# A change to a kernel

A Trainium2 kernel in raw Bass. Each change is traced through the code before it is run; then its result is given, and at the end why.

## The inputs

From the reference program:

~~~python
D_MODEL = 1024
BATCH = 1
SEQ = 256
DEPTH = 2
N_MEM = 256
HEAD_DIM = 64
N_MEM_HEADS = 4
MEM_WIDTH = N_MEM_HEADS * HEAD_DIM
CONV_WIDTH = D_MODEL - MEM_WIDTH
CONV_K = 3
N_Q_HEADS = CONV_WIDTH // HEAD_DIM
N_KV_HEADS = 4
GROUP = N_Q_HEADS // N_KV_HEADS
Q_WIDTH = N_Q_HEADS * HEAD_DIM
KV_WIDTH = N_KV_HEADS * HEAD_DIM
A_PROJ = 3 * CONV_WIDTH + MEM_WIDTH
B_PROJ = Q_WIDTH + MEM_WIDTH
WINDOW = 128
BLOCK = 128
REL_BUCKETS = 32
REL_MAX_DIST = 128
D_FF = ((8 * D_MODEL + 3 * 256 - 1) // (3 * 256)) * 256
N_A = DEPTH // 2
N_B = DEPTH - N_A
EPS = 1e-5
N_MIXERS = 2
N_ML_LAYERS = (DEPTH + 1) // 2
N_NSA_LAYERS = DEPTH // 2
RMS_EPS = 1e-6
LN_EPS = 1e-6
NEG_INF = -1e30
ML_INNER = 2 * D_MODEL
ML_HEADS = 4
ML_DH = ML_INNER // ML_HEADS
ML_CONV = 4
ML_QKV_BLK = 4
ML_NBLK = ML_INNER // ML_QKV_BLK
ML_CHUNK = 64
NSA_HEADS = 16
NSA_GROUPS = 4
NSA_HPG = NSA_HEADS // NSA_GROUPS
NSA_DK = 64
NSA_DV = 64
NSA_INNER = NSA_HEADS * NSA_DV
ROPE_DIM = NSA_DK // 4
def setup_inputs(seed=0):
    out = dict(first_inputs(seed))
    for name, value in second_inputs(seed + 1).items():
        if name != "x":
            out[name + "_2"] = value
    return out
def setup_inputs(seed=0):
    import zlib
    import numpy as np
    out = dict(_drawn_inputs(seed))
    spreads = {}
    factors = {'kv_norm': 3.934,
     'b_sinks': 6.75,
     'mem_norm': 7.967,
     'ml_conv_b_2': 3.077,
     'ml_ln_w_2': 5.395,
     'ml_skip_2': 8.0,
     'nsa_norm_2': 8.0,
     'nsa_b_gate_2': 8.0,
     'nsa_cmp_pe_2': 4.659,
     'final_norm_2': 2.957}
    for name, (base, spread) in spreads.items():
        noise = np.random.default_rng([zlib.crc32(name.encode()), seed]).standard_normal(out[name].shape)
        drawn = base * np.exp(spread * noise) if base else spread * noise
        out[name] = __import__('jax').numpy.asarray(drawn.astype(out[name].dtype))
    for name, factor in factors.items():
        out[name] = (out[name] * factor).astype(out[name].dtype)
    return out
~~~

## The kernel

This version passes the check below. Parts that the changes do not touch are left out, as marked.

~~~python
from contextlib import ExitStack
import numpy as np
import concourse.bass as bass
from concourse import mybir
F32 = mybir.dt.float32
F32R = mybir.dt.float32r
ALU = mybir.AluOpType
ACT = mybir.ActivationFunctionType
AX_X = mybir.AxisListType.X
P = 128
T = 256
D = 1024
KC = D // P
HD = 64
# ... lines 15 to 21 left out
ML_HEADS = 4
ML_CH = 16
ML_SCALE = 512 ** -0.5
NCMP = 15
RING = 6
RAW = 3
AHEAD = 4
# ... lines 29 to 38 left out
        self.u, self.n, self.bank, self.free = u, n, bank, free
_units = 0
_chunks = []
def _plan(entries, banks):
    global _units
    out = {}
    for i, e in enumerate(entries):
        if e[0] == "out":
            out[e] = _units
            _units += 1
            continue
        bank = banks[len(out) % len(banks)] if isinstance(banks, list) else banks(e)
        last = [c.n for c in _chunks if c.bank == bank]
        c = Chunk(_units, len(_chunks), bank, last[-1] + 1 if last else 0)
        _chunks.append(c)
        out[e] = c
        _units += 2 if e[0] in ("V", "vs", "vw") else 1
    return out
def _trip(j):
    return [("u", j), ("b", j), ("c", j)]
A_PRE = [("qm", 0), ("qm", 1)] + _trip(0) + [("K", 0, 0), ("K", 0, 1), ("V", 0)]
A_FILL = [_trip(1), [("K", 1, 0), ("K", 1, 1)], _trip(2), [("V", 1)], _trip(3), _trip(4), _trip(5)]
B_PRE = [("K", 0), ("K", 1), ("V", 0), ("q", 0), ("q", 1)]
B_FILL = [[("q", i // 2 + 2)] if i % 2 == 1 else [] for i in range(12)]
N_PRE = [("kc", 0), ("kc", 1), ("vc", 0), ("vc", 1), ("ks", 0), ("ks", 1), ("kw", 0), ("kw", 1), ("vs",), ("vw",),
# ... lines 64 to 68 left out
OUT_ORDER = [("out", k) for k in range(KC)]
# ... lines 70 to 75 left out
PA = _plan(A_PRE + _flat(A_FILL), [1, 3, 7])
PA_OUT = _plan(OUT_ORDER, [])
PF0 = _plan(FFN_ORDER, _ffn_bank)
PB = _plan(B_PRE + _flat(B_FILL), [1, 3, 7])
PB_OUT = _plan(OUT_ORDER, [])
PF1 = _plan(FFN_ORDER, _ffn_bank)
# ... lines 82 to 85 left out
    if kind == "x":
        return 4 + c % 3
    return (3, 7)[c - Z_LATE] if c in Z_EARLY else 5 + c if c < 2 else (5, 3)[c % 2]
# ... lines 89 to 100 stand in the diff
DRAIN = 5
OUT_FROM = {0: 7, 4: 17, 20: 17}
Y_A_SLOTS = [0, 1, 2, 3, 6, 4, 5, 7]
# ... lines 104 to 108 left out
Y_OF_PAIR = [Y_A_SLOTS.index(6), Y_A_SLOTS.index(7)] + [Y_B + i for i in range(8)] + [Y_N + i for i in range(8)]
# ... lines 110 to 120 left out
def build(nc, xT, memT, stream, cols_d, ident_d, causal_d, bias_d, swamask_d, rope_d, perm_d, sel_d, bd_d, wif_d,
          gatew_d, w1_d, w2_d, out):
    with ExitStack() as ctx:
        def sem(name):
            return ctx.enter_context(nc.semaphore(name))
# ... lines 126 to 148 left out
        Rm = own("Rm", [P, T])
        std = own("std", [P, T])
        cols = own("cols", [P, NCOLS])
        ident = own("ident", [P, P])
        ones = own("ones", [P, P])
        causal = own("causal", [P, P])
        rope = own("rope", [P, 2, T])
        perm = own("perm", [P, P])
        sel4 = own("sel4", [4, 4, P])
        w2 = own("w2", [P, 2, HD])
# ... lines 159 to 174 left out
        E = region(16384)
        F = region(12 * 384 * 4)
# ... lines 177 to 180 left out
        gatew = place("gatew", E + 13824, [P, KC, 48])
# ... lines 182 to 197 left out
        biasm = place("biasm", F, [P, 12, 384])
        swamask = place("swamask", Dr + 4096, [P, 384])
# ... lines 200 to 230 left out
        blk = place("blk", F, [P, 2, 16, 4, NCMP])
# ... lines 232 to 240 left out
        h1 = place("h1", E + 11264, [P, 2, 4 * NCMP])
        n_y = place("n_y", E + 11776, [P, T])
        n_e = place("n_e", E + 12800, [P, 2, T])
        kcmp = place("kcmp", E + 14848, [P, 2, NCMP])
        vcmp = place("vcmp", E + 14976, [NCMP, 4, HD])
        ps = ctx.enter_context(nc.psum_tensor("ps", [P, 8, 512], F32))
        def col(name, i=0, n=1, rows=slice(0, P)):
            if name == "final1*ml":
                return gain2[:, i:i + 1]
            a = COLS[name][0] + i
# ... lines 251 to 257 stand in the diff
        proj_taken = sem("proj_taken")
        consts_set = sem("consts_set")
        sq_summed, rt_ready, coef_ready, probs2_ready = (
            sem("sq_summed"), sem("rt_ready"), sem("coef_ready"), sem("probs2_ready"))
        sq_added = sem("sq_added")
        q_cos = sem("q_cos")
        gain2_ready, ms_ready = sem("gain2_ready"), sem("ms_ready")
        x_ready, sq_ready, sumsq_ready, std_ready, rms_ready = (
            sem("x_ready"), sem("sq_ready"), sem("sumsq_ready"), sem("std_ready"), sem("rms_ready"))
        hi_ready, lo_ready = sem("hi_ready"), sem("lo_ready")
        rrow_turned, rcol_ready = sem("rrow_turned"), sem("rcol_ready")
        silu_ready, prod_ready, yhi_ready, y_ready = (
            sem("silu_ready"), sem("prod_ready"), sem("yhi_ready"), sem("y_ready"))
        bias_ready = sem("bias_ready")
        scores_ready, rowmax_ready, exp_ready, probs_ready, turned, pT_copied, pT2_copied, head_out = (
            sem("scores_ready"), sem("rowmax_ready"), sem("exp_ready"), sem("probs_ready"), sem("turned"),
            sem("pT_copied"), sem("pT2_copied"), sem("head_out"))
        conv_ready, xconv_ready, qk_ready, qk_copied, vT_ready, vT_copied, vt_ready, vt_copied = (
            sem("conv_ready"), sem("xconv_ready"), sem("qk_ready"), sem("qk_copied"), sem("vT_ready"),
            sem("vT_copied"), sem("vt_ready"), sem("vt_copied"))
        gsum_ready, g_negabs, g_exp, g_ln, g_ready, g_m, g_em_ready, g_turned, gcol_ready = (
            sem("gsum_ready"), sem("g_negabs"), sem("g_exp"), sem("g_ln"), sem("g_ready"), sem("g_m"),
            sem("g_em_ready"), sem("g_turned"), sem("gcol_ready"))
        mS, mB, m_e, m_w, m_mask, m_em, m_s, m_num, m_den, m_sq, m_var, m_v, m_std, m_done, v_centred = (
            sem(n) for n in ("mS", "mB", "m_e", "m_w", "m_mask", "m_em", "m_s", "m_num", "m_den", "m_sq", "m_var",
                             "m_v", "m_std", "m_done", "v_centred"))
        q_turned, q_roped, gw_ready, cols_landed = (
            sem("q_turned"), sem("q_roped"), sem("gw_ready"), sem("cols_landed"))
        glog_ready, gexp_ready, gates_ready, glog_done = (
            sem("glog_ready"), sem("gexp_ready"), sem("gates_ready"), sem("glog_done"))
        blk_ready, h1_sum, h1_ready, cmp_sum, cmp_ready = (
            sem("blk_ready"), sem("h1_sum"), sem("h1_ready"), sem("cmp_sum"), sem("cmp_ready"))
        acc_done, z_exp, z_den, z_inv, z_silu = (sem(n) for n in ("acc_done", "z_exp", "z_den", "z_inv", "z_silu"))
        dve_chain, act_chain = sem("dve_chain"), sem("act_chain")
        out_stored = sem("out_stored")
        def z_of(c):
            return zlo[:, c, :] if c < 8 else zhi[:, c - 8, :]
        NEEDS = {}
        for c in range(2):
            NEEDS["mem", 0, c] = PA["K", 0, 1].n + 1
# ... lines 298 to 300 left out
        for c in range(8):
            NEEDS["nsa", 0, c] = PN["q", c].n + 1
        class Chain:
            def __init__(self, eng, s):
                self.eng, self.sem, self.n, self.loop = eng, s, 0, 0
            def __call__(self, ins):
                ins.then_inc(self.sem, 1)
                self.n += 1
                self.eng.wait_ge(self.sem, self.n + self.loop)
        block = ctx.enter_context(nc.Block())
        @block.sync
        def _(sp):
            sp.dma_start(raw[:, 0, :], stream[0]).then_inc(landed[0], 16)
            sp.dma_start(cols[:], cols_d).then_inc(cols_landed, 16)
            for p in range(4):
                sp.dma_start(x[:, 2 * p:2 * p + 2, :], xT[:, 2 * p:2 * p + 2, :]).then_inc(x_landed[p], 16)
            for u in range(1, RAW):
                sp.dma_start(raw[:, u % RAW, :], stream[u]).then_inc(landed[u % RAW], 16)
            def load(u, s):
                sp.wait_ge(wl_ready, u - RAW + 1)
                sp.dma_start(raw[:, s % RAW, :], stream[u]).then_inc(landed[s % RAW], 16)
# ... lines 322 to 332 stand in the diff
            for u in range(UNITS // RING * RING, UNITS):
                load(u, u)
            for p in range(4):
                sp.wait_ge(x_ready, 29 + p)
                sp.dma_start(out[:, 2 * p:2 * p + 2, :], x[:, 2 * p:2 * p + 2, :]).then_inc(out_stored, 16)
            sp.wait_ge(out_stored, 64)
        @block.tensor
        def _(pe):
# ... lines 341 to 346 left out
            def project_to(u, s, bank, free, hx, first=None):
                if free is not None:
                    pe.wait_ge(proj_taken, free)
                weights(u)
                for k in range(KC):
                    if first is not None:
# ... lines 353 to 397 left out
            def turn_r(r, norm, bank):
                pe.wait_ge(rms_ready, norm + 1)
                for st in range(2):
                    mm = pe.transpose(ps[:, bank, st:st + 1], r[0:1, st * P:st * P + P], ident[0:1, 0:1])
                mm.then_inc(rrow_turned, 1)
            def attend(a, b, plan, fills, hx, out_plan, y0, slots):
                done = 0
                for i in range(a, b + DRAIN):
                    if i < b:
                        scores(i)
                    kind, c = kind_at(fills, i - a - 1)
                    if plan is PN and kind == "q":
                        rope_turn(4 + c, 7, T)
                    if a <= i - 3 < b:
                        turn(i - 3)
                    if a <= i - 4 < b:
# ... lines 414 to 419 stand in the diff
                for k in range(done, KC):
                    out_unit(k, out_plan, y0, slots, b, plan)
            def out_unit(k, out_plan, y0, slots, b, plan):
                if k == 0:
                    pe.wait_ge(exp_ready, b)
                    pe.wait_ge(proj_taken, max(c.n for c in plan.values()) + 1)
                pe.wait_ge(y_ready, y0 + k + 1)
                accumulate(out_plan["out", k], out_plan["out", k], slots[k], k == 0, k == KC - 1)
            def fill(i, plan, fills, hx):
                for e in fills[i]:
                    kind, c = kind_at(fills, i - 1)
                    if plan is PN and kind == "q":
                        pe.wait_ge(rt_ready, c - 1)
                    if e[0] == "V":
                        project_tokens(plan[e], hxm)
                    else:
                        project(plan[e], hxm if e[0] == "K" else hx)
            def scores(t):
                kind, layer, i = TASKS[t]
                c, par = i // 2, i % 2
                rows = slice(HD * par, HD * par + HD)
# ... lines 441 to 450 left out
                elif kind == "swa":
                    for st in range(2):
                        mm = pe.matmul(sa[:, st * P:st * P + P + st * P], qm[rows, c, st * P:st * P + P],
                                       kb[rows, c // 3, 0:P + st * P], start=True, stop=True)
                else:
                    pe.wait_ge(q_roped, 5 + c)
                    kc = c // 4
                    for st in range(2):
                        tok = slice(st * P, st * P + P)
                        o = slice(st * P, st * P + P + st * P)
                        pe.matmul(sa[:, o], nqr[rows, c, tok], ks[rows, kc, 0:P + st * P], start=True, stop=True)
                        pe.matmul(sb[:, o], nqr[rows, c, tok], kw[rows, kc, 0:P + st * P], start=True, stop=True)
                        mm = pe.matmul(sa[:, 384 + NCMP * st:384 + NCMP * st + NCMP], nq[rows, c, tok],
                                       kcmp[rows, kc, :], start=True, stop=True)
                mm.then_inc(scores_ready, 1)
            def turn(t):
# ... lines 467 to 472 stand in the diff
                        pe.wait_ge(pT2_copied, t - NSA[0])
                elif t >= 2:
                    pe.wait_ge(pT_copied, t - 1)
                pr = prob[:, t % 3, :]
                if kind == "mem":
                    for st in range(2):
                        for mt in range(2):
                            mm = pe.transpose(ps[:, 4 + t % 2, mt * T + st * P:mt * T + st * P + P],
                                              pr[:, st * T + mt * P:st * T + mt * P + P], ident[:])
                else:
                    for b in range(2 if kind == "nsa" else 1):
                        for k in range(3):
                            mm = pe.transpose(ps[:, 4 + (b if kind == "nsa" else t % 2), k * P:k * P + P],
                                              pr[:, b * 416 + k * P:b * 416 + k * P + P], ident[:])
                    if kind == "nsa":
                        for st in range(2):
                            mm = pe.transpose(ps[0:NCMP, 4 + st, 384:512],
                                              pr[:, 384 + NCMP * st:384 + NCMP * st + NCMP], ident[:])
                mm.then_inc(turned, 1)
            def head(t):
# ... lines 493 to 496 left out
                if par == 0 and kind == "nsa" and c >= 1:
# ... lines 498 to 500 left out
                rows = slice(HD * par, HD * par + HD)
# ... lines 502 to 504 left out
                if kind == "mem":
                    if layer == 0:
                        pe.wait_ge(proj_taken, PA["V", 0].n + 1)
                    h = i
                    for mt in range(2):
                        mm = pe.matmul(o, mv[:, layer, mt, h * HD:h * HD + HD], pt[:, mt * T:mt * T + T],
                                       start=(mt == 0), stop=(mt == 1))
                elif kind == "swa":
                    g = 2 * (c // 3) + par
                    pe.matmul(o, vb[:, 0, g * HD:g * HD + HD], pt[:, 0:T], start=True, stop=False)
                    mm = pe.matmul(o1, vb[:, 1, g * HD:g * HD + HD], pt[:, T:T + P], start=False, stop=True)
                else:
                    pe.wait_ge(pT2_copied, t - NSA[0] + 1)
                    g = 2 * (c // 4) + par
                    gc = slice(g * HD, g * HD + HD)
# ... lines 520 to 523 left out
                    cmp_p = pt[0:NCMP, :].rearrange("p (s c) -> p s c", s=2)[:, :, 384:512]
                    mm = pe.matmul(o, vcmp[:, g, :], cmp_p, start=False, stop=True)
                mm.then_inc(head_out, 1)
            def ffn(plan, norm, y0, hs):
                u0, n0 = plan["g", 0].u, plan["g", 0].n
                project(plan["g", 0], hxa, 8 * hs)
                project(plan["up", 0], hxa)
                sumsq(0, norm)
                project(plan["g", 1], hxa)
                project(plan["up", 1], hxa)
# ... lines 534 to 547 left out
            for j, e in enumerate(A_PRE):
                if e[0] == "V":
                    project_tokens(PA[e], hxm)
                elif e[0] == "K":
# ... lines 552 to 565 stand in the diff
            sumsq(0, 3)
            project_tokens(PB["V", 0], hxb)
            turn_r(R, 3, 4)
            project(PB["q", 0], hxa, 32)
            project(PB["q", 1], hxa)
            attend(SWA[0], MEM_B[1], PB, B_FILL, hxa, PB_OUT, Y_B, range(KC))
# ... lines 572 to 583 left out
            def gate_sums(c):
# ... lines 585 to 594 left out
                for st in range(2):
                    mm = pe.transpose(ps[:, 7, st * P:st * P + P], vTc[:, c % 2, st * P:st * P + P], ident[:])
                mm.then_inc(vt_ready, 1)
            for c in range(ML_CH + 2):
                if c < ML_CH:
                    project(PM["x", c], hxa, 48 if c == 0 else None)
                else:
                    project(PM["z", c - ML_CH], hxa)
                if c == 1:
                    sumsq(0, 5)
                if c == 2:
                    sumsq(1, 6)
                    for z in Z_EARLY:
                        project(PM["z", z], hxa)
# ... lines 609 to 613 left out
                if c == 3:
                    pe.wait_ge(proj_taken, PM["z", Z_EARLY[1]].n + 1)
# ... lines 616 to 618 left out
            def ml_scores(h):
                if h >= 2:
                    pe.wait_ge(m_s, h - 1)
                for c in range(4):
                    pe.matmul(ps[:, h % 2, 0:T], mkk[:, 4 * h + c, 0:P], mq[:, 4 * h + c, :], start=(c == 0),
                              stop=(c == 3))
                for c in range(4):
                    mm = pe.matmul(ps[:, h % 2, T:T + P], mkk[:, 4 * h + c, P:T], mq[:, 4 * h + c, P:T],
                                   start=(c == 0), stop=(c == 3))
                mm.then_inc(mS, 1)
            def ml_rows(h):
                if h >= 1:
                    pe.wait_ge(m_em, h)
# ... lines 632 to 637 stand in the diff
            mm.then_inc(g_turned, 1)
            pe.wait_ge(vt_copied, ML_CH)
            pe.wait_ge(g_em_ready, 1)
# ... lines 641 to 662 left out
            def gate_chunks(a, b):
                for c in range(a, b):
                    project(PM["z", c], hxa)
            def ml_out(a, b):
                for c in range(a, b):
                    pe.wait_ge(y_ready, Y_ML + c + 1)
                    u = PM_OUT["out", c]
# ... lines 670 to 677 stand in the diff
                gate_chunks(*Z_BEHIND[h])
                if h == ML_HEADS - 1:
                    pe.wait_ge(proj_taken, PM["z", Z_LATE - 1].n + 1)
# ... lines 681 to 683 left out
            def rope_turn(r, bank, at):
                e = (("ks", 0), ("ks", 1), ("kw", 0), ("kw", 1))[r] if r < 4 else ("q", r - 4)
                pe.wait_ge(proj_taken, PN[e].n + 1)
                if 2 <= r < 6:
                    pe.wait_ge(q_roped, r - 1)
                src = (ks[:, 0, :], ks[:, 1, :], kw[:, 0, :], kw[:, 1, :])[r] if r < 4 else nq[:, r - 4, :]
                pe.matmul(ps[:, bank, at:at + T], perm[:], src, start=True, stop=True).then_inc(q_turned, 1)
            def compress(kv, t0, t1):
                if t0 == 0:
                    pe.wait_ge(blk_ready, kv + 1)
                for t in range(t0, t1):
                    mm = pe.matmul(ps[:, 1 + kv, 0:4 * NCMP], w1[:, kv, t, :],
# ... lines 696 to 698 left out
            def compress_out(kv):
                pe.wait_ge(h1_ready, kv + 1)
                if kv == 1:
                    pe.wait_ge(cmp_ready, 1)
                for g in range(4):
                    h1g = h1[:, kv, g * NCMP:g * NCMP + NCMP]
                    if kv == 0:
                        rows = slice(HD * (g % 2), HD * (g % 2) + HD)
                        mm = pe.matmul(ps[rows, 4, g // 2 * NCMP:g // 2 * NCMP + NCMP], w2[:, 0, :], h1g,
                                       start=True, stop=True)
                    else:
                        mm = pe.matmul(ps[0:NCMP, 4, HD + g * HD:2 * HD + g * HD], h1g, w2[:, 1, :],
                                       start=True, stop=True)
                mm.then_inc(cmp_sum, 1)
            for j, e in enumerate(N_PRE):
                if e[0] in ("vs", "vw"):
                    project_tokens(PN[e], hxa)
                else:
                    project(PN[e], hxa, 56 if j == 0 else None)
# ... lines 718 to 728 left out
                if j == 9:
                    pe.wait_ge(gw_ready, 1)
                    pe.wait_ge(proj_taken, PN["vs",].n + 1)
# ... lines 732 to 738 left out
                    mm.then_inc(glog_done, 1)
                if j == 11:
                    rope_turn(4, 0, 0)
# ... lines 742 to 749 stand in the diff
        @block.scalar
        def _(act):
            link = Chain(act, act_chain)
            def split(v):
                if v >= RING:
                    act.wait_ge(unit_done, v - RING + 1)
                act.wait_ge(landed[v % RAW], 16 * (v // RAW + 1))
                act.activation(wh[:, v % RING, :], raw[:, v % RAW, :], ACT.Copy).then_inc(wh_ready, 1)
            def ahead(u):
                if u + AHEAD < UNITS:
                    split(u + AHEAD)
            def ahead_in_loop(i, s):
                v = s + AHEAD
# ... lines 763 to 769 left out
            def split_and_square(src, hx, gain, rnd=None, landed=None):
                for p in range(4):
                    if landed is not None:
                        act.wait_ge(landed[p], 16)
                    if rnd is not None:
                        act.wait_ge(x_ready, 4 * rnd + p + 1)
                    if hx is not None:
                        for k in (2 * p, 2 * p + 1):
                            act.activation(hx[:, k, 0, :], src[:, k, :], ACT.Copy, scale=col(gain, k))\
                                .then_inc(hi_ready, 1)
                    act.activation(xsq[:, 2 * p:2 * p + 2, :], src[:, 2 * p:2 * p + 2, :], ACT.Square)\
                        .then_inc(sq_ready, 1)
            def highs(src, hx, gain):
                for k in range(KC):
                    act.activation(hx[:, k, 0, :], src[:, k, :], ACT.Copy, scale=col(gain, k)).then_inc(hi_ready, 1)
# ... lines 785 to 788 left out
            def attend(a, b, plan, fills, out_plan):
                done = 0
                for i in range(a, b + DRAIN):
                    if a <= i - 4 < b:
                        copy_turned(i - 4)
                    if i - DRAIN >= a and (i - DRAIN) % 2 == 1:
                        head_high(i - DRAIN)
                    if a <= i - 2 < b and TASKS[a][0] == "nsa":
                        normalise_window(i - 2)
                    if a <= i - 1 < b:
                        exps(i - 1)
                    for e in (fills[i - a - 1] if 1 <= i - a <= len(fills) else []):
                        if e[0] == "c":
                            high(t_y[:], e[1], e[1])
                        if e[0] == "z":
                            act.wait_ge(proj_taken, plan[e].n + 1)
                            act.activation(n_e[:, e[1] % 2, :], zs[:, e[1], :], ACT.Exp, scale=-1.0)\
                                .then_inc(z_exp, 1)
                    for e in (fills[i - a] if i - a < len(fills) else []):
                        ahead_of(plan[e], e)
                    if i - a >= OUT_FROM[a]:
                        ahead(out_plan["out", done])
                        done += 1
                for k in range(done, KC):
                    ahead(out_plan["out", k])
# ... lines 814 to 839 left out
            def normalise_window(t):
                act.wait_ge(coef_ready, t - NSA[0] + 1)
# ... lines 842 to 845 left out
            def copy_turned(t):
# ... lines 847 to 851 left out
                if kind == "nsa":
                    act.activation(pT[0:NCMP, t % 2, 384:512], ps[0:NCMP, 4, 384:512], ACT.Copy)
                bank = 4 if kind == "nsa" else 4 + t % 2
                act.activation(pT[:, t % 2, 0:n], ps[:, bank, 0:n], ACT.Copy).then_inc(pT_copied, 1)
                if kind == "nsa":
                    act.activation(pT[0:NCMP, t % 2, 896:1024], ps[0:NCMP, 5, 384:512], ACT.Copy)
                    act.activation(pT[:, t % 2, 512:896], ps[:, 5, 0:384], ACT.Copy).then_inc(pT2_copied, 1)
            def head_high(t):
                kind, layer, i = TASKS[t]
                c = i // 2 + (6 if kind == "mem" else 0)
                if kind == "nsa":
# ... lines 863 to 870 left out
            def high(src, slot, m):
                act.wait_ge(prod_ready, m + 1)
                act.activation(y[:, slot, 0, :], src, ACT.Copy).then_inc(yhi_ready, 1)
            def ffn(plan, norm, m0, rnd, gain):
                u0, n0 = plan["g", 0].u, plan["g", 0].n
# ... lines 876 to 893 left out
                        ahead_in_loop(i, s0 + 3 * j + 2)
                ahead(u0 + 3 * FC - 1)
# ... lines 896 to 905 stand in the diff
                if j == 1:
                    split_and_square(mem, hxm, "mem_norm")
# ... lines 908 to 911 left out
            attend(*MEM_A, PA, A_FILL, PA_OUT)
# ... lines 913 to 920 left out
            attend(SWA[0], MEM_B[1], PB, B_FILL, PB_OUT)
# ... lines 922 to 929 left out
            for c in range(ML_CH + 2):
                if c < ML_CH:
                    ahead(PM["x", c].u)
                    if c == 2:
                        for z in Z_EARLY:
                            ahead(PM["z", z].u)
# ... lines 936 to 939 left out
                elif c < ML_CH + 2:
                    ahead(PM["z", c - ML_CH].u)
# ... lines 942 to 965 left out
            def gate_silu(c):
                act.wait_ge(proj_taken, PM["z", Z_LATE - 1].n + 1)
                if c >= 2:
                    act.wait_ge(prod_ready, M_ML + c - 1)
                act.activation(z_s[:, c % 2, :], z_of(c), ACT.Silu).then_inc(silu_ready, 1)
# ... lines 971 to 998 left out
            for j, e in enumerate(N_PRE):
# ... lines 1000 to 1002 left out
                if j in (8, 11):
                    kv = int(j == 11)
                    act.wait_ge(h1_sum, kv + 1)
                    act.activation(h1[:, kv, :], ps[:, 1 + kv, 0:4 * NCMP], ACT.Silu).then_inc(h1_ready, 1)
# ... lines 1007 to 1013 left out
        def _(dve):
            link = Chain(dve, dve_chain)
            def low(s, wait):
                dve.wait_ge(wh_ready, wait)
                dve.tensor_tensor(wl[:, s % RING, :], raw[:, s % RAW, :], wh[:, s % RING, :].bitcast(F32),
                                  ALU.subtract).then_inc(wl_ready, 1)
# ... lines 1020 to 1030 left out
            def invert(norm, dst):
                dve.wait_ge(std_ready, norm + 1)
                dve.reciprocal(dst[:], std[:]).then_inc(rms_ready, 1)
                dve.wait_ge(rms_ready, norm + 1)
            def take_from(u, bank, dst, r, scale=None):
                dve.wait_ge(unit_done, u + 1)
                src = ps[:, bank, 0:T]
                if scale is None:
                    dve.tensor_tensor(dst, src, r[:], ALU.mult).then_inc(proj_taken, 1)
                else:
                    dve.scalar_tensor_tensor(out=dst, in0=src, scalar=scale, in1=r[:], op0=ALU.mult,
# ... lines 1042 to 1046 left out
            def take(c, dst, r, scale=None):
                take_from(c.u, c.bank, dst, r, scale)
            def take_tokens(c, dst):
                dve.wait_ge(unit_done, c.u + 2)
                for st in range(2):
                    mm = dve.tensor_scalar(dst[:, st, :], ps[:, c.bank, st * T:st * T + T], rcol[:, st:st + 1],
# ... lines 1053 to 1057 left out
            def residual(rnd, u_last, after=None):
                for p in range(4):
# ... lines 1060 to 1065 left out
                    if after is not None and p:
                        after(p - 1)
                if after is not None:
                    after(3)
                ahead(u_last)
            def low_part(src, slot, yi):
                dve.wait_ge(yhi_ready, yi + 1)
                dve.tensor_tensor(y[:, slot, 1, :], src, y[:, slot, 0, :].bitcast(F32), ALU.subtract)\
                    .then_inc(y_ready, 1)
            def attend(a, b, plan, fills, take_fill, out_plan):
                nsa = TASKS[a][0] == "nsa"
                taken = 0
                for i in range(a, b + DRAIN):
                    done = i - DRAIN if i - DRAIN >= a and (i - DRAIN) % 2 == 1 else None
                    if done is not None and nsa:
                        gate_pair(done)
                    t = i if i < b else None
                    u = i - 2 if a <= i - 2 < b else None
                    if nsa:
                        maxima_and_probs(None, u)
                        u = None
                    if done is not None:
                        head_low(done)
                    kind, c = kind_at(fills, i - a - 2)
                    if nsa and kind == "z":
                        dve.wait_ge(z_den, c + 1)
                        dve.reciprocal(n_e[:, c % 2, :], n_e[:, c % 2, :]).then_inc(z_inv, 1)
                    last = fills[i - a - 1] if 1 <= i - a <= len(fills) else []
# ... lines 1094 to 1099 stand in the diff
                        dve.wait_ge(q_roped, 4 + c)
                        dve.tensor_tensor(rt[:], ps[:, 7, T:2 * T], rope[:, 1, :], ALU.mult).then_inc(rt_ready, 1)
                    for e in (fills[i - a] if i - a < len(fills) else []):
                        ahead_of(plan[e], e)
                    if i - a >= OUT_FROM[a]:
                        ahead(out_plan["out", taken])
                        taken += 1
                for k in range(taken, KC - 1):
                    ahead(out_plan["out", k])
            def maxima_and_probs(t, u):
# ... lines 1110 to 1116 left out
                kt = TASKS[t][0] if t is not None else None
                ku, _, iu = TASKS[u] if u is not None else (None, 0, 0)
# ... lines 1119 to 1122 left out
                if ku:
                    v = u % 3
                    n = 6 if ku == "nsa" else 2
# ... lines 1126 to 1128 left out
                elif kt == "swa":
                    ht = swa_head(TASKS[t][2])
                    sa = ps[:, 2 * b, 0:384]
                    mark("biased", dve.tensor_tensor(sa, sa, biasm[:, ht, :], ALU.add))
                elif kt == "nsa":
                    both = ps[:, 2 * b:2 * b + 2, :]
                    diag = both.rearrange("p a (i c) -> p a i c", c=T)[:, :, :, 0:P]
                    dve.tensor_tensor(diag, diag, causal[:].unsqueeze(1).unsqueeze(1).to_broadcast([P, 2, 2, P]),
                                      ALU.add)
                    cm = ps[:, 2 * b, 384:384 + 2 * NCMP]
                    mark("biased", dve.tensor_tensor(cm, cm, col("cmpmask", 0, 2 * NCMP), ALU.add))
# ... lines 1140 to 1149 left out
                elif kt == "nsa":
# ... lines 1151 to 1159 left out
                elif ku == "nsa":
# ... lines 1161 to 1169 left out
                if ku == "nsa":
                    dve.wait_ge(coef_ready, u - NSA[0] + 1)
# ... lines 1172 to 1187 left out
            def head_low(t):
                kind, layer, i = TASKS[t]
                c = i // 2 + (6 if kind == "mem" else 0)
                low_part(n_y[:] if kind == "nsa" else ps[:, 6, 0:T], c, Y_OF_PAIR[t // 2])
            def ffn(plan, norm, si0, y0, rnd, u_last, gain, stage):
                residual(rnd, u_last, lambda p: lows(x, hxa, gain, stage, (2 * p, 2 * p + 1)))
                u0 = plan["g", 0].u
# ... lines 1195 to 1206 left out
                up(u0 + 1, plan["up", 0].n, 0, si0, y0)
# ... lines 1208 to 1210 left out
                up(u0 + 3, plan["up", 1].n, 1, si0 + 1, y0 + 1)
                ahead(u0 + 4)
                shift, s0 = divmod(u0 + 5, RING)
                n0 = plan["g", 0].n
# ... lines 1215 to 1226 left out
            dve.memset(cu[:, 0:2], 0.0)
            dve.memset(eps[:, 2:3], 1.0).then_inc(consts_set, 1)
            dve.wait_ge(cols_landed, 16)
# ... lines 1230 to 1238 stand in the diff
                    take_tokens(c, mv[:, e[1], :, :])
                elif e[0] == "K":
                    take(c, mk[:, e[1], e[2], :], Rm)
                elif e[0] == "qm":
                    take(c, qm[:, e[1], :], R, scale=SCALE)
                else:
                    take(c, {"u": t_u, "b": t_b, "c": t_c}[e[0]][:], R)
# ... lines 1246 to 1256 left out
                low_part(t_y[:], j, Y_A_SLOTS.index(j))
            for j, e in enumerate(A_PRE):
                if e == ("K", 0, 0):
                    ahead(PA[e].u)
                    invert(1, Rm)
                    take_from(PA[e].u, PA[e].bank, mk[:, 0, 0, :], Rm)
                    continue
                ahead_of(PA[e], e)
                if e == ("V", 0):
                    take_rcol(0, 4)
# ... lines 1267 to 1276 stand in the diff
            ahead(PB["K", 0].u)
            ahead(PB["K", 1].u)
            invert(3, R)
# ... lines 1280 to 1285 left out
            for c in range(2):
                ahead(PB["q", c].u)
                take(PB["q", c], qm[:, c, :], R, scale=SCALE)
            def take_b(e):
                take(PB[e], qm[:, e[1], :], R, scale=SCALE)
            attend(SWA[0], MEM_B[1], PB, B_FILL, take_b, PB_OUT)
# ... lines 1292 to 1309 left out
            for c in range(ML_CH + 3):
                if c < ML_CH:
                    xp = xpad[:, c % 2, :]
                    ch = PM["x", c]
                    ahead(ch.u)
                    if c == 0:
# ... lines 1316 to 1319 left out
                        invert(6, Rm)
                        link(dve.tensor_tensor(Rm[:], Rm[:], R[:], ALU.mult))
                    if c >= 2:
                        dve.wait_ge(vT_ready, c - 1)
                    take_from(ch.u, ch.bank, xp[:, 3:T + 3], Rm)
# ... lines 1325 to 1335 left out
                    if c == 2:
                        for z in Z_EARLY:
                            ahead(PM["z", z].u)
                            take(PM["z", z], z_of(z), Rm)
# ... lines 1340 to 1350 left out
                if ML_CH <= c < ML_CH + 2:
                    ahead(PM["z", c - ML_CH].u)
            dve.wait_ge(gsum_ready, 1)
            dve.tensor_scalar(g_i[:], ps[0:4, 3, 0:T], col("bif", rows=slice(0, 4)), None, ALU.add)
            link(dve.tensor_scalar(g_f[:], ps[32:36, 3, 0:T], col("bif", rows=slice(32, 36)), None, ALU.add))
            link(dve.tensor_scalar(g_n[:], g_f[:], -1.0, None, ALU.mult))
# ... lines 1357 to 1362 stand in the diff
            link(dve.memset(g_f[:], 1.0))
            link(dve.tensor_tensor_scan(g_F[:], g_f[:], g_n[:], 0.0, ALU.mult, ALU.add))
# ... lines 1365 to 1383 left out
            def gate_chunks(a, b):
                for c in range(a, b):
                    ahead(PM["z", c].u)
                    take(PM["z", c], z_of(c), Rm)
            def gated(a, b):
                for c in range(a, b):
# ... lines 1390 to 1396 left out
                            .then_inc(prod_ready, 1)
                    if c >= 1:
# ... lines 1399 to 1406 stand in the diff
                if h + 1 < ML_HEADS:
                    decays(h + 1)
                gate_chunks(*Z_BEFORE[h])
                if h == ML_HEADS - 1:
                    gated(0, 3)
                if h + 1 < ML_HEADS:
# ... lines 1413 to 1421 left out
                gate_chunks(*Z_BEHIND[h])
                if h == ML_HEADS - 1:
# ... lines 1424 to 1430 left out
                if h == ML_HEADS - 1:
# ... lines 1432 to 1438 left out
                if h == ML_HEADS - 1:
# ... lines 1440 to 1446 left out
            residual(4, PM_OUT["out", ML_CH - 1], lambda p: lows(x, hxa, "nsa", 7, (2 * p, 2 * p + 1)))
            def rotate(r, bank, at):
                src = (ks[:, 0, :], ks[:, 1, :], kw[:, 0, :], kw[:, 1, :])[r] if r < 4 else nq[:, r - 4, :]
                dst = src if r < 4 else nqr[:, r - 4, :]
                dve.wait_ge(q_turned, r + 1)
                dve.tensor_tensor(rt[:], ps[:, bank, at:at + T], rope[:, 1, :], ALU.mult)
                link(dve.tensor_tensor(dst, src, rope[:, 0, :], ALU.mult))
                dve.tensor_tensor(dst, dst, rt[:], ALU.add).then_inc(q_roped, 1)
                dve.wait_ge(q_roped, r + 1)
            def blocks(kv, kc):
                view = kraw[:, kc, :].rearrange("p (b a q) -> p a b q", a=8, q=2)
                for par in range(2):
                    rows = slice(HD * par, HD * par + HD)
                    pos = col("pe", 32 * kv, 32, rows).rearrange("p (a q) -> p a q", q=2)
                    for q in range(2):
                        for th in range(2):
                            e = dve.tensor_tensor(
                                blk[HD * q:HD * q + HD, kv, 8 * th:8 * th + 8, 2 * kc + par, :],
                                view[rows, :, th:th + NCMP, q],
                                pos[:, 8 * th:8 * th + 8, q].unsqueeze(2).to_broadcast([HD, 8, NCMP]), ALU.add)
                return e
            for j, e in enumerate(N_PRE):
                c = PN[e]
# ... lines 1470 to 1479 left out
                elif e[0] == "q":
                    take(c, nq[:, e[1], :], R, scale=SCALE)
                elif j:
                    take(c, {"kc": kraw, "vc": kraw, "ks": ks, "kw": kw}[e[0]][:, e[1], :], R)
# ... lines 1484 to 1503 left out
            link(e)
            rotate(4, 0, 0)
# ... lines 1506 to 1513 stand in the diff
                else:
                    take(PN[e], zs[:, e[1], :], R)
            attend(*NSA, PN, N_FILL, take_n, PN_OUT)
# ... lines 1517 to 1520 left out
        def _(pool):
            def sum_squares(n):
                for p in range(1, 4):
                    pool.wait_ge(sq_ready, 4 * n + p + 1)
                    q = xsq2 if n == 6 else xsq
                    if p > 1:
                        pool.wait_ge(sq_added, 2 * n + p - 1)
                    e = nc.gpsimd.tensor_tensor(q[:, 0:2, :], q[:, 0:2, :], q[:, 2 * p:2 * p + 2, :], ALU.add)
# ... lines 1529 to 1538 stand in the diff
            pool.dma_start(bdv[:], bd_d[:, 2]).then_inc(bd_landed, 16)
            sum_squares(6)
            pool.wait_ge(sumsq_ready, 7)
            pool.dma_start(wif[:], wif_d).then_inc(wif_landed, 16)
            for h in range(ML_HEADS):
# ... lines 1544 to 1549 left out
            sum_squares(7)
            for i in range(len(N_FILL) + 1):
# ... lines 1552 to 1556 left out
                if kind == "q":
                    pool.wait_ge(proj_taken, PN[e].n + 1)
                    nc.gpsimd.tensor_tensor(nqr[:, e[1], :], nq[:, e[1], :], rope[:, 0, :], ALU.mult)\
# ... lines 1560 to 1567 left out
def stream_units(a):
# ... lines 1569 to 1586 left out
    def head_cols(heads):
        return np.concatenate([np.arange(h * HD, h * HD + HD) for h in heads])
    w = a["a_w_in"][0]
    for e in A_PRE + _flat(A_FILL):
# ... lines 1591 to 1629 left out
def lay_out(a):
# ... lines 1631 to 1673 left out
    rope = np.zeros((P, 2, T), f)
    rope[:, 0] = 1
    perm = np.zeros((P, P), f)
# ... lines 1677 to 1694 left out
    gatew = np.asarray(a["nsa_w_in_2"])[0][:, 3584:3632].reshape(KC, P, 48).transpose(1, 0, 2)
    w1 = np.asarray(a["nsa_cmp_w1_2"])[0].reshape(2, 16, P, P).transpose(2, 0, 1, 3)
    w2 = np.asarray(a["nsa_cmp_w2_2"])[0].transpose(1, 0, 2)
# ... lines 1698 to 1717 left out
~~~

## The check

Each version is built for the chip and then run in the instruction-level simulator with its race detector on. The run must end, and the outputs must be finite and agree with the reference within bounds. A version can fail by a data race, a semaphore race, a deadlock, NaN or inf, wrong values, a read of memory that it has not written, or a refusal by the build. The simulator fills memory that was never written with NaN and refuses most reads of bytes that still belong to an earlier tile.

## Change 1, to the kernel above

~~~diff
--- before.py
+++ after.py
@@ -89,12 +89,12 @@
 PM = _plan([("x", c) for c in range(3)] + [("z", c) for c in Z_EARLY] + [("x", c) for c in range(3, ML_CH)]
            + [("z", c) for c in range(Z_LATE)], _ml_bank)
 PM_OUT = _plan([("out", c) for c in range(ML_CH)], [])
-PN = _plan(N_PRE, [5, 6, 7])
+PN = _plan(N_PRE, lambda e: 2 if e == N_PRE[3] else 5 + (N_PRE.index(e) - (N_PRE.index(e) > 3)) % 3)
 PN.update(_plan(_flat(N_FILL), [7]))
 PN_OUT = _plan(OUT_ORDER, [])
 UNITS = _units
-Z_BEFORE = [(2, 4), (5, 7), (8, 10), (11, 14)]
-Z_BEHIND = [(4, 5), (7, 8), (10, 11), (14, 14)]
+Z_BEFORE = [(2, 4), (5, 7), (8, 11), (12, 14)]
+Z_BEHIND = [(4, 5), (7, 8), (11, 12), (14, 14)]
 TASKS = ([("mem", 0, i) for i in range(4)] + [("swa", 0, i) for i in range(12)]
          + [("mem", 1, i) for i in range(4)] + [("nsa", 0, i) for i in range(16)])
 MEM_A, SWA, MEM_B, NSA = (0, 4), (4, 16), (16, 20), (20, 36)
@@ -251,7 +251,7 @@
             return cols[rows, a:a + n]
         landed = [sem(f"landed{i}") for i in range(RAW)]
         x_landed = [sem(f"x_landed{i}") for i in range(4)]
-        mem_landed, consts_landed = sem("mem_landed"), sem("consts_landed")
+        mem_landed, ident_landed, consts_landed = sem("mem_landed"), sem("ident_landed"), sem("consts_landed")
         bias_landed, bd_landed, wif_landed, w1_landed = (
             sem("bias_landed"), sem("bd_landed"), sem("wif_landed"), sem("w1_landed"))
         wh_ready, wl_ready, unit_done = sem("wh_ready"), sem("wl_ready"), sem("unit_done")
@@ -322,11 +322,7 @@
             sp.dma_start(mem[:], memT).then_inc(mem_landed, 16)
             for u in range(RAW, RING):
                 load(u, u)
-            for dst, src in ((ident[:], ident_d), (causal[:], causal_d), (rope[:], rope_d), (perm[:], perm_d),
-                             (sel4[:], sel_d), (w2[:], w2_d), (gatew[:], gatew_d)):
-                sp.dma_start(dst, src).then_inc(consts_landed, 16)
-            sp.dma_start(biasm[:], bias_d).then_inc(bias_landed, 16)
-            sp.dma_start(swamask[:], swamask_d).then_inc(bias_landed, 16)
+            sp.dma_start(ident[:], ident_d).then_inc(ident_landed, 16)
             with sp.Fori(1, UNITS // RING) as i:
                 for s in range(RING):
                     load(RING * i + s, s)
@@ -414,6 +410,8 @@
                         head(i - 4)
                     if i - a < len(fills):
                         fill(i - a, plan, fills, hx)
+                    if plan is PN and i - a == 1:
+                        compress_out(1)
                     if i - a >= OUT_FROM[a]:
                         out_unit(done, out_plan, y0, slots, b, plan)
                         done += 1
@@ -467,6 +465,7 @@
                 kind, layer, i = TASKS[t]
                 pe.wait_ge(probs_ready, t + 1)
                 if kind == "nsa":
+                    pe.wait_ge(cmp_ready, 2)
                     pe.wait_ge(probs2_ready, t - NSA[0] + 1)
                     pe.wait_ge(pT_copied, t)
                     if t > NSA[0]:
@@ -552,14 +551,15 @@
                     project(PA[e], hxm, 8 if e == ("K", 0, 0) else None)
                 else:
                     project(PA[e], hxa, 0 if j == 0 else None)
-                if j == 1:
+                if j == 0:
                     sumsq(0, 0)
                 if e == ("K", 0, 0):
                     sumsq(2, 1)
                 if e[0] == "V":
-                    pe.wait_ge(consts_landed, 16 * 7)
+                    pe.wait_ge(ident_landed, 16)
                     turn_r(Rm, 1, 4)
             attend(*MEM_A, PA, A_FILL, hxa, PA_OUT, 0, Y_A_SLOTS)
+            pe.wait_ge(consts_landed, 16 * 6)
             ffn(PF0, 2, Y_FFN0, 2)
             project(PB["K", 0], hxb, 24)
             project(PB["K", 1], hxb)
@@ -632,6 +632,7 @@
                 pe.matmul(ps[:, 2, 0:T], sel4[:, h, :], g_M[:], start=True, stop=True)
                 pe.matmul(ps[:, 2, T:2 * T], sel4[:, h, :], g_em[:], start=True, stop=True).then_inc(mB, 1)
             ml_scores(0)
+            ml_scores(1)
             pe.wait_ge(g_ready, 1)
             for st in range(2):
                 mm = pe.transpose(ps[:, 3, T + 4 * st:T + 4 * st + 4], g_g[0:4, st * P:st * P + P], ident[0:4, 0:4])
@@ -670,8 +671,9 @@
                     accumulate(u, u, c % 4, c == 0, c == ML_CH - 1)
             ml_rows(0)
             for h in range(ML_HEADS):
+                if 0 < h < ML_HEADS - 1:
+                    ml_scores(h + 1)
                 if h + 1 < ML_HEADS:
-                    ml_scores(h + 1)
                     ml_rows(h + 1)
                 gate_chunks(*Z_BEFORE[h])
                 ml_values(h)
@@ -742,8 +744,7 @@
                     pe.wait_ge(glog_ready, 1)
                     compress_out(0)
             rope_turn(5, 3, 0)
-            compress_out(1)
-            pe.wait_ge(cmp_ready, 2)
+            pe.wait_ge(cmp_ready, 1)
             pe.wait_ge(q_roped, 6)
             attend(*NSA, PN, N_FILL, hxa, PN_OUT, Y_N, range(KC))
             sumsq(0, 8)
@@ -896,10 +897,11 @@
             split(0)
             act.wait_ge(cols_landed, 16)
             split_and_square(x, hxa, "mix0", landed=x_landed)
-            for v in range(1, AHEAD):
-                split(v)
+            split(1)
+            split(2)
             act.wait_ge(consts_set, 2)
             root(0, 0)
+            split(3)
             act.wait_ge(mem_landed, 16)
             for j, e in enumerate(A_PRE):
                 ahead_of(PA[e], e)
@@ -1094,6 +1096,10 @@
                     for e in last:
                         take_fill(e)
                     maxima_and_probs(t, u)
+                    if nsa and i - a == 1:
+                        dve.wait_ge(cmp_sum, 2)
+                        dve.tensor_copy(vcmp[:].rearrange("p g d -> p (g d)"), ps[0:NCMP, 4, HD:5 * HD])\
+                            .then_inc(cmp_ready, 1)
                     kind, c = kind_at(fills, i - a - 1)
                     if nsa and kind == "q":
                         dve.wait_ge(q_turned, 5 + c)
@@ -1230,9 +1236,10 @@
             low(0, 1)
             lows(x, hxa, "mix0", 0)
             dve.tensor_tensor(gain2[:], col("final1", 0, KC), col("ml", 0, KC), ALU.mult).then_inc(gain2_ready, 1)
-            for v in range(1, AHEAD):
-                low(v, v + 1)
+            low(1, 2)
+            low(2, 3)
             invert(0, R)
+            low(3, 4)
             def take_a(e):
                 c = PA[e]
                 if e[0] == "V":
@@ -1267,10 +1274,10 @@
                 take_a(e)
                 if j == 1:
                     lows(mem, hxm, "mem_norm", 1)
-            dve.wait_ge(consts_landed, 16 * 7)
+            attend(*MEM_A, PA, A_FILL, take_a, PA_OUT)
+            dve.wait_ge(consts_landed, 16 * 6)
             link(dve.tensor_copy(gwh[:], gatew[:]))
             dve.tensor_tensor(gwl[:], gatew[:], gwh[:].bitcast(F32), ALU.subtract).then_inc(gw_ready, 1)
-            attend(*MEM_A, PA, A_FILL, take_a, PA_OUT)
             ffn(PF0, 2, S_FFN0, Y_FFN0, 0, PA_OUT["out", 7], "ffn0", 2)
             residual(1, PF0["out", FC - 1], lambda p: lows(x, hxb, "kv", 3, (2 * p, 2 * p + 1)))
             dve.wait_ge(bias_ready, 1)
@@ -1357,6 +1364,8 @@
             dve.tensor_tensor(g_n[:], g_n[:], g_f[:], ALU.min).then_inc(g_negabs, 1)
             dve.wait_ge(vt_copied, ML_CH)
             centre(ML_HEADS - 1)
+            for c in range(2):
+                take(PM["z", c], z_of(c), Rm)
             dve.wait_ge(g_ln, 1)
             link(dve.tensor_scalar(g_n[:], g_f[:], 0.0, None, ALU.min))
             link(dve.tensor_tensor(g_n[:], g_n[:], g_e[:], ALU.subtract))
@@ -1399,8 +1408,6 @@
                         low_part(z_y[:, (c - 1) % 2, :], (c - 1) % 4, Y_ML + c - 1)
                         if c < ML_CH:
                             ahead(PM_OUT["out", c - 1])
-            for c in range(2):
-                take(PM["z", c], z_of(c), Rm)
             decays(0)
             weigh(0)
             for h in range(ML_HEADS):
@@ -1506,8 +1513,6 @@
             dve.wait_ge(cmp_sum, 1)
             dve.tensor_copy(kcmp[:].rearrange("p k c -> p (k c)"), ps[:, 4, 0:2 * NCMP]).then_inc(cmp_ready, 1)
             rotate(5, 3, 0)
-            dve.wait_ge(cmp_sum, 2)
-            dve.tensor_copy(vcmp[:].rearrange("p g d -> p (g d)"), ps[0:NCMP, 4, HD:5 * HD]).then_inc(cmp_ready, 1)
             def take_n(e):
                 if e[0] == "q":
                     take(PN[e], nq[:, e[1], :], R, scale=SCALE)
@@ -1529,10 +1534,16 @@
                     e.then_inc(sq_added if p < 3 else sq_summed, 1)
             sum_squares(0)
             sum_squares(1)
+            for dst, src in ((causal[:], causal_d), (rope[:], rope_d), (perm[:], perm_d), (sel4[:], sel_d),
+                             (w2[:], w2_d), (gatew[:], gatew_d)):
+                pool.dma_start(dst, src).then_inc(consts_landed, 16)
+            sum_squares(2)
+            pool.dma_start(biasm[:], bias_d).then_inc(bias_landed, 16)
+            pool.dma_start(swamask[:], swamask_d).then_inc(bias_landed, 16)
             pool.wait_ge(bias_landed, 32)
             nc.gpsimd.tensor_tensor(biasm[:], biasm[:], swamask[:].unsqueeze(1).to_broadcast([P, 12, 384]),
                                     ALU.add).then_inc(bias_ready, 1)
-            for n in range(2, 6):
+            for n in range(3, 6):
                 sum_squares(n)
             pool.wait_ge(x_ready, 16)
             pool.dma_start(bdqk[:], bd_d[:, 0:2]).then_inc(bd_landed, 16)
~~~

### Trace

1. Hunks in the diff's order.
- `PN`: `N_PRE[3]` moves to bank 2, the others rotate over 5, 6, 7. `Z_BEFORE`/`Z_BEHIND`: z chunks 10 and 11 move earlier.
- New semaphore `ident_landed`.
- SP loads only `ident`. The other six constants, `biasm` and `swamask` leave its queue.
- PE `attend`: `compress_out(1)` at `i - a == 1`.
- PE `turn`: waits `cmp_ready` 2.
- PE: `sumsq(0, 0)` at j 0, the `ident_landed` wait, and `consts_landed` 96 before `ffn(PF0...)`.
- PE: `ml_scores(1)` ahead of `g_ready`, with its loop adjusted.
- PE before NSA: `compress_out(1)` and the `cmp_ready` 2 wait go, a `cmp_ready` 1 wait comes.
- ACT: `root(0, 0)` before `split(3)`. DVE: `invert(0, R)` before `low(3, 4)`.
- DVE: the `vcmp` copy moves into NSA `attend`; the `gwh`/`gwl` work moves after `attend(*MEM_A...)`.
- DVE: the takes of z 0 and z 1 move before `g_ln`.
- Pool: six constant DMAs after `sum_squares(1)`, two bias DMAs after `sum_squares(2)`.

2. PN banks. Indices 0, 1, 2 give banks 5, 6, 7; index 3 gives 2; indices 4, 5, 6 give 5, 6, 7; 7, 8, 9 give 5, 6, 7, so `vs` is in 6 and... the formula is `5 + (index - 1) % 3`, so index 4 gives 5 + 3 % 3 = 5, index 7 gives 5 + 6 % 3 = 5, index 8 gives 6, index 9 gives 7. `_plan` takes `free` from the last chunk of the same bank, so reuse between projections follows the new table. Is bank 2 free for index 3? The first PN projection waits on `hxa` from residual 4, behind the ML work on DVE. `compress(1, ...)` later writes bank 2 after `blk_ready` 2, which rests on the taken `vc` chunk. The rope banks of the first four turns are left out. No printed fault.

3. Z lists. The ranges run 2-3, 4, 5-6, 7, 8-10, 11, 12-13: every chunk once, in order. Late banks alternate 5 and 3, as `c % 2` says, and `proj_taken` guards each. The count closes.

4. `ident`. PE's first printed transposition is in `turn_r(Rm, 1, 4)`, after `ident_landed` 16. One DMA adds 16, so the full value means landed, as the Trainium skill's DMA page states. Closed.

5. Other constants. Six DMAs give 96. DVE waits for 96 before reading `gatew`, PE before FFN 0. `causal`, `rope` and `perm` are first read in NSA by printed lines. Pool's rope multiply comes much later, and Pool issued the DMA itself; issue is not landing, but DVE's q0 rotation and the proj chain stand behind the 96 wait. Does `gatew` at E + 13824 survive MEM_A? The other tenants of E in that phase are left out; the printed ones (`h1`, `n_y`, `n_e`, `kcmp`, `vcmp`) belong to NSA. Not decidable.

6. Bias. `bias_landed` 32 is two DMAs; Pool waits, then raises `bias_ready`, and DVE waits for that before B. `sum_squares(2)` needs `sq_ready` 12, from the FFN 0 round, which does not need the bias. Tenants of Dr + 4096 are left out. No printed cycle.

7. Start. ACT does split 0, 1, 2, then root 0, which needs PE's `sumsq(0, 0)`. PE reaches it after `qm` 0, needing unit 0 only, whose high and low parts are ready. Then DVE inverts and `low(3, 4)` waits for split 3. SP's load 3 needs `wl_ready` 1. No cycle.

8. ML. `ml_scores(1)` writes bank 1 and reads q/k chunks 4 to 7. Scores 0 alone precede it; the gate sums over all 16 chunks come earlier on PE, though their waits are left out. The loop issues scores 2 at h 1 and 3 at h 2, each once. The z 0/1 takes keep their place in the `proj_taken` sequence, since no take lies between old and new positions in printed lines.

9. The moved compression. `compress(kv)` sums into `ps[:, 1 + kv, 0:60]`: bank 1 for kv 0, bank 2 for kv 1. ACT reads it at j 11: `act.wait_ge(h1_sum, kv + 1)`, then Silu from `ps[:, 1 + kv, ...]`, then `h1_ready` 2. Before the change PE ran `pe.wait_ge(h1_ready, kv + 1)` in `compress_out(1)` ahead of `attend`. Which wait keeps PE off bank 2 now?
By hand: `cmp_ready` 1 covers only kv 0; `q_roped` 6 is raised by DVE's `rotate(5, 3, 0)`, which no longer has a `cmp_sum` 2 wait near it. At i = 20, `scores(20)` uses banks 0 and 1; bank 1 is covered by `h1_ready` 1. At i = 21, `scores(21)` uses the pair at 2 * (21 % 2) = 2, so banks 2 and 3, and comes first in the iteration. `compress_out(1)` with `h1_ready` 2 comes after `fill`.

10. Could another wait cover it? `fill(0)` at i = 20 needs the high part of its unit, split AHEAD = 4 units before, so ahead of ACT's j 11 Silu. DVE's q1 take and rotation depend on PE and earlier splits. `q_roped` 5 is DVE's. Lines 441 to 450 of `scores` are left out; a reuse wait on the exps of two tasks earlier would be met by MEM_B's, already past. So ACT's read of bank 2 and PE's matmul into columns 0 onward of bank 2 have no printed order. The Trainium skill's PSUM page says such an overlap on one bank and quadrant is a collision, with reads returning wrong data.

11. Bank 4. `compress_out(1)` writes columns 64 to 319; DVE copies them and raises `cmp_ready` 2; `turn(20)` at i = 23 waits for it. Closed. A cycle? DVE at i = 21 waits `cmp_sum` 2 before its `rt_ready` increment, while PE's `fill(1)` may wait `rt_ready` 1 ahead of `compress_out(1)`. That closes into a deadlock only if `fills[0]` is a q entry and `fills[1]` is not empty. `N_FILL` is left out, so this stays possible.

12. Weighing. The removed early `h1_ready` 2 wait leaves bank 2 unordered at `scores(21)`, on printed lines. The possible cycle lies later in the same iteration and hangs on an unseen list. The forecast is a data race on bank 2, with deadlock as the second candidate.

Verdict before the run: it fails with a data race (chance of passing: 25 in 100).

### Result

The version failed with a data race.

~~~text
PsumBankConflict: PSUM bank conflict (core 0): PE WRITE(ps) and the earlier Activation READ(ps) both use PSUM bank 2, partitions 0-31, and nothing orders them: the earlier instruction is Activation instruction #672 and engine PE is only synchronized with Activation instructions through #671.
Prior Instruction I-7024 : ACT Activation wait:S[h1_sum]>=2 out=[dt.float32@h1_143_set+60:[[120, 128], [1, 60]]] in=[dt.float32@ps_set+1024:[[4096, 128], [1, 60]], 0, 1, 0] func=ActivationFunctionType.Silu  update:S[h1_ready]++1
Current Instruction I-4853 :  PE Matmult wait:S[q_roped]>=5 out=[dt.float32@ps_set+1024:[[4096, 128], [1, 128]]] in=[dt.float32@ks_137_set+32768:[[512, 64], [1, 128]], dt.float32@nqr_136_set+131072:[[2048, 64], [1, 128]]] start_tensor_calc=True stop_tensor_calc=True tile_size=(64, 128) tile_position=(64, 0) 
~~~

## Trying a fix

Step 9 found it and step 12 settled it: I-7024 is the kv 1 Silu raising `h1_ready` to 2 (Activation #672), I-4853 is a matmul of `scores(21)` into bank 2. `compress_out(1)`, which holds the missing wait, must precede that call; there it also precedes step 11's possible cycle.

~~~diff
--- before.py
+++ after.py
@@ -400,4 +400,6 @@
                 done = 0
                 for i in range(a, b + DRAIN):
+                    if plan is PN and i - a == 1:
+                        compress_out(1)
                     if i < b:
                         scores(i)
@@ -411,6 +413,4 @@
                     if i - a < len(fills):
                         fill(i - a, plan, fills, hx)
-                    if plan is PN and i - a == 1:
-                        compress_out(1)
                     if i - a >= OUT_FROM[a]:
                         out_unit(done, out_plan, y0, slots, b, plan)
~~~

PE now meets `h1_ready` 2 before `scores(21)`, and ACT raises it before its own `attend`. `cmp_sum` 2 no longer stands behind `fill(1)`, so DVE's wait cannot close a cycle through `rt_ready`. Bank 4 is free after `cmp_ready` 1, and `turn(20)` still waits for `cmp_ready` 2. No count changes. Left-out fills and region tenants may still hide a second fault, but a pass is likely. Chance of passing: 86 in 100.

The patched version passed the check.

The run confirms that the patched lines order the Silu before `scores(21)`; the patched version was not run on a chip. The patch cures the fault. It gives up the call's place behind `scores(21)` and `fill(1)`, but the call stays behind `scores(20)`. The whole call did not have to precede `scores(21)`, as the try says: a bare `pe.wait_ge(h1_ready, 2)` there would order the Silu as well, but it would leave step 11's possible cycle open. That ACT raises `h1_ready` 2 "before its own `attend`" rests partly on left-out lines. No run showed the cycle of step 11, so its removal is not tested alone.

## Why change 1 failed

The deciding rule is in the message and in the Trainium skill's PSUM page: two engines on one bank and quadrant must be ordered. Before the change, the `h1_ready` 2 wait inside `compress_out(1)`, called ahead of `attend`, gave that order. On a chip an overlap raises a collision error and spoils the read, and an early PE write would replace the h1 sums.

The trace in hindsight. The forecast of the trace was right. Steps 9 and 10 decided it, and they hold: they followed the lost `h1_ready` 2 wait to `scores(21)`, ahead of `compress_out(1)` in the same iteration. The message confirms the missing order, which the trace could only call likely because lines of `scores` are left out.

The first run never reached step 11's possible cycle, which needs a q entry in `fills[0]` and a non-empty `fills[1]`, both unprinted. The patched version does not have it: there `compress_out(1)` precedes `fill(1)`, so `cmp_sum` 2 does not wait for `rt_ready` 1. Its pass also settles, for the simulator, the doubts about the tenants of E and Dr + 4096 in steps 5 and 6.

To carry over. When a call that contains a wait is moved later, list every access the wait had been ordering besides the call's own operands, above all another engine's last read of a PSUM bank that the next phase writes first.
